# Sample attention: weights of the sixteen new keys applied directly to the resident V tile, replacing the per-pair V copies

A Trainium2 kernel in raw Bass, reviewed for correctness before it was run.

## The reference

~~~python
import math
import jax, jax.numpy as jnp
from jax import lax
import numpy as np
D_MODEL = 1024
BATCH = 1
SEQ = 512
DEPTH = 2
DEC_BATCH = 8
DEC_SEQ = 16
PAST_LEN = 1024
CHUNK = 64
Q_BLOCK = 128
N_A_LAYERS = max(1, DEPTH // 2)
N_B_LAYERS = DEPTH - N_A_LAYERS
DH_A = 64
H_A = D_MODEL // (2 * DH_A)
DV_A = 2 * DH_A
H_B = 16
DH_B = D_MODEL // H_B
D_FF = ((8 * D_MODEL + 3 * 256 - 1) // (3 * 256)) * 256
ROPE_THETA = 10000.0
EPS = 1e-6
kernel_name = 'yoco_diffattn_stickbreaking_stream_step'
def rms_norm(x, g):
    xf = x.astype(jnp.float32)
    y = xf * lax.rsqrt(jnp.mean(xf * xf, axis=-1, keepdims=True) + EPS)
    return (y * g.astype(jnp.float32)).astype(x.dtype)
def rope(x, pos):
    half = DH_A // 2
    inv = ROPE_THETA ** (-jnp.arange(half, dtype=jnp.float32) / half)
    ang = pos.astype(jnp.float32)[:, None] * inv[None, :]
    cos = jnp.cos(ang)[None, :, None, None, :]
    sin = jnp.sin(ang)[None, :, None, None, :]
    xf = x.astype(jnp.float32)
    x1, x2 = xf[..., :half], xf[..., half:]
    out = jnp.concatenate([x1 * cos - x2 * sin, x2 * cos + x1 * sin], axis=-1)
    return out.astype(x.dtype)
def diff_attention(q, k, v, lam, q_pos0):
    Tq, Tk = q.shape[1], k.shape[1]
    scale = DH_A ** -0.5
    outs = []
    for start in range(0, Tq, Q_BLOCK):
        stop = min(start + Q_BLOCK, Tq)
        last = q_pos0 + stop - 1
        k_end = min(Tk, (last // CHUNK + 1) * CHUNK)
        qb, kb, vb = q[:, start:stop], k[:, :k_end], v[:, :k_end]
        s = jnp.einsum('bqhcd,bkhcd->bhcqk', qb, kb).astype(jnp.float32) * scale
        q_chunk = (q_pos0 + jnp.arange(start, stop)) // CHUNK
        k_chunk = jnp.arange(k_end) // CHUNK
        mask = k_chunk[None, :] <= q_chunk[:, None]
        p = jax.nn.softmax(jnp.where(mask, s, -jnp.inf), axis=-1)
        w = p[:, :, 0] - lam * p[:, :, 1]
        outs.append(jnp.einsum('bhqk,bkhd->bqhd', w.astype(v.dtype), vb))
    return jnp.concatenate(outs, axis=1)
def stick_breaking_attention(q, k, v, q_pos0):
    Tq, Tk = q.shape[1], k.shape[1]
    scale = DH_B ** -0.5
    outs = []
    for start in range(0, Tq, Q_BLOCK):
        stop = min(start + Q_BLOCK, Tq)
        k_end = max(1, min(Tk, q_pos0 + stop - 1))
        qb, kb, vb = q[:, start:stop], k[:, :k_end], v[:, :k_end]
        z = jnp.einsum('bqhd,bkhd->bhqk', qb, kb).astype(jnp.float32) * scale
        q_pos = q_pos0 + jnp.arange(start, stop)
        mask = jnp.arange(k_end)[None, :] < q_pos[:, None]
        log_1m = jnp.where(mask, jax.nn.log_sigmoid(-z), 0.0)
        suffix = lax.cumsum(log_1m, axis=3, reverse=True) - log_1m
        a = jnp.where(mask, jnp.exp(jax.nn.log_sigmoid(z) + suffix), 0.0)
        outs.append(jnp.einsum('bhqk,bkhd->bqhd', a.astype(v.dtype), vb))
    return jnp.concatenate(outs, axis=1)
def swiglu(h, w_gate_up, w_down):
    gu = h @ w_gate_up
    g, u = gu[..., :D_FF], gu[..., D_FF:]
    return (jax.nn.silu(g) * u) @ w_down
def diff_attn_layer(h, past_k, past_v, pos0, w_qkv, g_q, g_k, lam_p, g_sub, w_o, lam_init):
    B, T, _ = h.shape
    nqk = H_A * 2 * DH_A
    qkv = h @ w_qkv
    q = qkv[..., :nqk].reshape(B, T, H_A, 2, DH_A)
    k = qkv[..., nqk:2 * nqk].reshape(B, T, H_A, 2, DH_A)
    v = qkv[..., 2 * nqk:].reshape(B, T, H_A, DV_A)
    pos = pos0 + jnp.arange(T, dtype=jnp.int32)
    q = rope(rms_norm(q, g_q), pos)
    k = rope(rms_norm(k, g_k), pos)
    k_all = k if past_k is None else jnp.concatenate([past_k, k], axis=1)
    v_all = v if past_v is None else jnp.concatenate([past_v, v], axis=1)
    lp = lam_p.astype(jnp.float32)
    lam = jnp.exp(jnp.sum(lp[0] * lp[1])) - jnp.exp(jnp.sum(lp[2] * lp[3])) + lam_init
    o = diff_attention(q, k_all, v_all, lam, pos0)
    o = rms_norm(o, g_sub) * (1.0 - lam_init)
    return o.reshape(B, T, H_A * DV_A) @ w_o, k, v
def shared_kv(x, kv_norm_g, w_kv_s):
    B, T, _ = x.shape
    kv = rms_norm(x, kv_norm_g) @ w_kv_s
    k = kv[..., :H_B * DH_B].reshape(B, T, H_B, DH_B)
    v = kv[..., H_B * DH_B:].reshape(B, T, H_B, DH_B)
    return k, v
def stick_breaking_layer(h, k_all, v_all, pos0, w_q, w_o):
    B, T, _ = h.shape
    q = (h @ w_q).reshape(B, T, H_B, DH_B)
    o = stick_breaking_attention(q, k_all, v_all, pos0)
    return o.reshape(B, T, H_B * DH_B) @ w_o
def trunk(x, past_k_a, past_v_a, past_k_s, past_v_s, pos0,
          norm_mix_g, norm_ffn_g, w_qkv_a, q_norm_g_a, k_norm_g_a, lambda_a, subln_g_a, w_o_a,
          kv_norm_g, w_kv_s, w_q_b, w_o_b, w_gate_up, w_down):
    new_k_a, new_v_a = [], []
    k_s_new = v_s_new = k_s_all = v_s_all = None
    for i in range(DEPTH):
        h = rms_norm(x, norm_mix_g[i])
        if i < N_A_LAYERS:
            pk = None if past_k_a is None else past_k_a[i]
            pv = None if past_v_a is None else past_v_a[i]
            lam_init = 0.8 - 0.6 * math.exp(-0.3 * i)
            mix, nk, nv = diff_attn_layer(h, pk, pv, pos0, w_qkv_a[i], q_norm_g_a[i], k_norm_g_a[i],
                                          lambda_a[i], subln_g_a[i], w_o_a[i], lam_init)
            new_k_a.append(nk)
            new_v_a.append(nv)
        else:
            if i == N_A_LAYERS:
                k_s_new, v_s_new = shared_kv(x, kv_norm_g, w_kv_s)
                if past_k_s is None:
                    k_s_all, v_s_all = k_s_new, v_s_new
                else:
                    k_s_all = jnp.concatenate([past_k_s, k_s_new], axis=1)
                    v_s_all = jnp.concatenate([past_v_s, v_s_new], axis=1)
            j = i - N_A_LAYERS
            mix = stick_breaking_layer(h, k_s_all, v_s_all, pos0, w_q_b[j], w_o_b[j])
        x = x + mix
        x = x + swiglu(rms_norm(x, norm_ffn_g[i]), w_gate_up[i], w_down[i])
    return x, jnp.stack(new_k_a), jnp.stack(new_v_a), k_s_new, v_s_new
def setup_inputs(seed: int = 0) -> dict:
    key = jax.random.key(seed)
    ks = jax.random.split(key, 20)
    def nrm(k, shape, scale=1.0):
        return jax.random.normal(k, shape, jnp.float32) * scale
    qkv_cols = 2 * H_A * 2 * DH_A + H_A * DV_A
    return {
        'x_prompt': nrm(ks[0], (BATCH, SEQ, D_MODEL)),
        'x_sample': nrm(ks[1], (DEC_BATCH, DEC_SEQ, D_MODEL)),
        'cache_k_a': nrm(ks[2], (N_A_LAYERS, DEC_BATCH, PAST_LEN, H_A, 2, DH_A)),
        'cache_v_a': nrm(ks[3], (N_A_LAYERS, DEC_BATCH, PAST_LEN, H_A, DV_A)),
        'cache_k_s': nrm(ks[4], (DEC_BATCH, PAST_LEN, H_B, DH_B)),
        'cache_v_s': nrm(ks[5], (DEC_BATCH, PAST_LEN, H_B, DH_B)),
        'norm_mix_g': 1.0 + nrm(ks[6], (DEPTH, D_MODEL), 0.02),
        'norm_ffn_g': 1.0 + nrm(ks[7], (DEPTH, D_MODEL), 0.02),
        'w_qkv_a': nrm(ks[8], (N_A_LAYERS, D_MODEL, qkv_cols), D_MODEL ** -0.5),
        'q_norm_g_a': 1.0 + nrm(ks[9], (N_A_LAYERS, DH_A), 0.02),
        'k_norm_g_a': 1.0 + nrm(ks[10], (N_A_LAYERS, DH_A), 0.02),
        'lambda_a': nrm(ks[11], (N_A_LAYERS, 4, DH_A), 0.1),
        'subln_g_a': 1.0 + nrm(ks[12], (N_A_LAYERS, DV_A), 0.02),
        'w_o_a': nrm(ks[13], (N_A_LAYERS, H_A * DV_A, D_MODEL), (H_A * DV_A) ** -0.5),
        'kv_norm_g': 1.0 + nrm(ks[14], (D_MODEL,), 0.02),
        'w_kv_s': nrm(ks[15], (D_MODEL, 2 * H_B * DH_B), D_MODEL ** -0.5),
        'w_q_b': nrm(ks[16], (N_B_LAYERS, D_MODEL, H_B * DH_B), D_MODEL ** -0.5),
        'w_o_b': nrm(ks[17], (N_B_LAYERS, H_B * DH_B, D_MODEL), (H_B * DH_B) ** -0.5),
        'w_gate_up': nrm(ks[18], (DEPTH, D_MODEL, 2 * D_FF), D_MODEL ** -0.5),
        'w_down': nrm(ks[19], (DEPTH, D_FF, D_MODEL), D_FF ** -0.5),
    }
def reference(x_prompt, x_sample, cache_k_a, cache_v_a, cache_k_s, cache_v_s,
              norm_mix_g, norm_ffn_g, w_qkv_a, q_norm_g_a, k_norm_g_a, lambda_a, subln_g_a, w_o_a,
              kv_norm_g, w_kv_s, w_q_b, w_o_b, w_gate_up, w_down):
    weights = (norm_mix_g, norm_ffn_g, w_qkv_a, q_norm_g_a, k_norm_g_a, lambda_a, subln_g_a, w_o_a,
               kv_norm_g, w_kv_s, w_q_b, w_o_b, w_gate_up, w_down)
    y_prompt, k_a_prompt, v_a_prompt, k_s_prompt, v_s_prompt = trunk(
        x_prompt, None, None, None, None, 0, *weights)
    past_len = cache_k_s.shape[1]
    y_sample, k_a_sample, v_a_sample, k_s_sample, v_s_sample = trunk(
        x_sample, cache_k_a, cache_v_a, cache_k_s, cache_v_s, past_len, *weights)
    return (y_prompt, y_sample, k_a_prompt, v_a_prompt, k_s_prompt, v_s_prompt,
            k_a_sample, v_a_sample, k_s_sample, v_s_sample)
_drawn_inputs = setup_inputs
def setup_inputs(seed=0):
    import zlib
    import numpy as np
    out = dict(_drawn_inputs(seed))
    spreads = {}
    factors = {'norm_ffn_g': 3.348,
     'q_norm_g_a': 3.154,
     'subln_g_a': 4.008,
     'kv_norm_g': 8.28,
     'cache_k_s': 4.686}
    for name, (base, spread) in spreads.items():
        noise = np.random.default_rng([zlib.crc32(name.encode()), seed]).standard_normal(out[name].shape)
        drawn = base * np.exp(spread * noise) if base else spread * noise
        out[name] = __import__('jax').numpy.asarray(drawn.astype(out[name].dtype))
    for name, factor in factors.items():
        out[name] = (out[name] * factor).astype(out[name].dtype)
    return out
~~~

## The kernel before

This version passed the check below.

Parts that the change does not touch are left out, as marked.

~~~python
from contextlib import ExitStack
import numpy as np
import concourse.bass as bass
from concourse import mybir
F32 = mybir.dt.float32
F32R = mybir.dt.float32r
BF16 = mybir.dt.bfloat16
ALU = mybir.AluOpType
ACT = mybir.ActivationFunctionType
AX = mybir.AxisListType
P = 128
D = 1024
KT = D // P
SEQ, DEC_B, DEC_T, PAST = 512, 8, 16, 1024
TOK = SEQ + DEC_B * DEC_T
TT = TOK // P
HALF = TOK // 2
DH = 64
D_FF = ((8 * D + 3 * 256 - 1) // (3 * 256)) * 256
UC = 256
QB = SEQ // P
G = 2
KEYS = PAST + DEC_T
N_PAIRS = DEC_B * G
EPS = 1e-6
LAM_INIT = 0.2
SCALE = DH ** -0.5
NEG = -2.0 ** 100
CHUNKS = [8, 8, 6]
assert sum(CHUNKS) * P == D_FF
M_A, M_B, M_ID, M_S, M_N = np.cumsum([0, P, P, P, DEC_T]).tolist()
C_ID, C_SEL, C_A, C_B, C_COS, C_SIN, C_N = np.cumsum([0, P, 64, 1, 1, TT * 32, TT * 32]).tolist()
S_G, S_SUB, S_QK, S_LAM, S_N = np.cumsum([0, 5 * KT, 1, 2 * DH, 4 * DH]).tolist()
G_MIX0, G_FFN0, G_KV, G_MIX1, G_FFN1 = range(5)
class Chain:
    def __init__(self, eng, sem):
        self.eng, self.sem, self.n = eng, sem, 0
    def link(self, ins):
        ins.then_inc(self.sem, 1)
        self.n += 1
        self.eng.wait_ge(self.sem, self.n)
def program(nc, a_x, a_w, a_ka, a_va, a_ks, a_vs, a_masks, a_const, a_small, o_y, o_ka, o_va, o_ks, o_vs):
    with ExitStack() as ctx:
        def sem(name):
            return ctx.enter_context(nc.semaphore(name))
        def sb(stack, name, shape, dt=F32):
            return stack.enter_context(nc.sbuf_tensor(name, shape, dt))
# ... lines 48 to 76 left out
            sb(s, "pad_h2", [P, 4096])
            h2_hi = sb(s, "h2_hi", [P, KT, TOK], F32R)
            sb(s, "pad_o", [P, 4 * KT * UC + 2 * KT * TOK + KT * SEQ + 256])
            o_hi = sb(s, "o_hi", [P, KT, TOK], F32R)
            o_lo = sb(s, "o_lo", [P, KT, TOK], F32R)
        with ExitStack() as s:
            sb(s, "pad_w", [P, 4096 + KT * TOK])
            kv = [[sb(s, f"kv{i}{h}", [P, KT * UC]) for i in (1, 2)] for h in range(2)]
            pp = sb(s, "pp", [P, 2, 2, SEQ])
            pw = sb(s, "pw", [P, 2, 2, SEQ + 4])
            qs = sb(s, "qs", [P, 2, KT, 2 * DEC_T])
            osb = sb(s, "osb", [P, G, P])
            sel = sb(s, "sel", [P, 64])
            sb(s, "pad_a", [P, 144])
            wt = sb(s, "wt", [P, 2, 2 * QB, P])
            sp = sb(s, "sp", [P, G, KEYS])
            vnew = sb(s, "vnew", [P, G, 512])
            sb(s, "pad_qkv", [P, 2 * KT * SEQ + TT * D])
            swn = sb(s, "swn", [P, G, P])
            swt0 = sb(s, "swt0", [P, KT * P])
        with ExitStack() as s:
            sb(s, "pad_sub", [P, 4096 + KT * TOK + 4 * KT * UC + 4 * SEQ + SEQ + 4])
            sub_hi = sb(s, "sub_hi", [P, SEQ], F32R)
            sb(s, "pad_sub2", [P, SEQ + 8])
            sub_lo = sb(s, "sub_lo", [P, SEQ], F32R)
        with ExitStack() as s:
            up = sb(s, "up", [P, 2, TOK])
            p5 = sb(s, "p5", [P, 2, HALF])
            sb(s, "pad_up", [P, 128])
            sg = sb(s, "sg", [P, 2, TOK])
            p1 = sb(s, "p1", [P, 2, HALF])
            sb(s, "pad_sg", [P, 128])
# ... lines 109 to 135 left out
        ps = ctx.enter_context(nc.psum_tensor("ps", [P, 8, 512], F32))
        def sems(prefix, names):
            return {n: sem(f"{prefix}_{n}") for n in names.split()}
        loaded = sems("in", "const masks small w0 w1 w2 tile0 tile2 x0 x1 x2 x3 raw0 raw1")
# ... lines 140 to 158 left out
        UNITS = u0
# ... lines 160 to 194 left out
        def first_lo(dve, i):
            dve.wait_ge(*((piece["hi"], i + 1) if i < 3 else (hi_done, 1)))
            k = slice(2 * i, 2 * i + 2)
            nc.vector.tensor_tensor(w_lo[0][:, k, :], w_raw[:, 0, k, :], w_hi[0][:, k, :].bitcast(F32),
                                    ALU.subtract).then_inc(piece["lo"] if i < 3 else lo_done, 1)
        def settle(eng):
            eng.sem_inc(settled, 1)
        def mm3(out, s_hi, s_lo, m_hi, m_lo, first, last):
            nc.tensor.matmul(out, s_hi, m_hi, start=first, stop=False, skip_group_check=True)
            nc.tensor.matmul(out, s_hi, m_lo, start=False, stop=False, skip_group_check=True)
# ... lines 205 to 207 left out
        class Norm:
# ... lines 209 to 217 left out
            def hi(self, act, t, x_ready):
                act.wait_ge(*x_ready)
                nc.scalar.activation(h_hi[:, t, :], xT[:, t, :], ACT.Copy, scale=self.g(t)).then_inc(norm["hi"], 1)
            def lo(self, dve, t):
                dve.wait_ge(norm["hi"], self.n * KT + t + 1)
# ... lines 223 to 249 left out
            def root(self, act, bank):
                if self.cols:
# ... lines 252 to 254 left out
                    act.wait_ge(norm["cols"], 2 * self.col_n + 1)
                    nc.scalar.activation(rstd_col, rstd_col, ACT.Exp, scale=-0.5).then_inc(norm["cols"], 1)
                if self.rows:
                    act.wait_ge(norm["ms"], self.row_n + 1)
                    nc.scalar.activation(rstd_row.rearrange("p (h n) -> p h n", h=2), ps[:, bank:bank + 2, 0:HALF],
                                         ACT.Ln, bias=eps, scale=1.0 / D).then_inc(norm["ln"], 1)
                    act.wait_ge(norm["ln"], self.row_n + 1)
                    nc.scalar.activation(rstd_row, rstd_row, ACT.Exp, scale=-0.5).then_inc(norm["rstd"], 1)
        mix = sems("mix", "f d s hi lo sq sum")
        class PairNorm(Norm):
# ... lines 265 to 273 left out
            def pair_act(self, act, p, between=None):
                m, e, o = self.i * 4 + p, xT[:, 2 * p, :], xT[:, 2 * p + 1, :]
                ge, go = self.g(2 * p), self.g(2 * p + 1)
                act.wait_ge(*self.x(p, 0))
                nc.scalar.activation(ha_hi[:, p, :], e[:, 0:HALF], ACT.Copy, scale=ge).then_inc(mix["hi"], 1)
                if m > 0:
                    act.wait_ge(mix["lo"], 4 * m)
                nc.scalar.activation(f11[:, :], e[:, 0:HALF], ACT.Copy, scale=ge).then_inc(mix["f"], 1)
                act.wait_ge(mix["d"], m + 1)
                nc.scalar.activation(hd_hi[:, p, :], fd[:, :], ACT.Copy, scale=ge).then_inc(mix["hi"], 1)
                self.square(act, 2 * p)
                act.wait_ge(*self.x(p, 1))
                nc.scalar.activation(f22[:, :], o[:, HALF:TOK], ACT.Copy, scale=go).then_inc(mix["f"], 1)
                nc.scalar.activation(ho_hi[:, p, :], o, ACT.Copy, scale=go).then_inc(mix["hi"], 1)
                if between is not None:
                    between()
# ... lines 290 to 305 left out
            def odd_dve(self, dve, p):
# ... lines 307 to 320 left out
                nc.vector.tensor_tensor(hs_lo[:, :, p, :], fs[:, :, :], hs_hi[:, :, p, :].bitcast(F32),
                                        ALU.subtract).then_inc(mix["lo"], 1)
            def difference(self, pool, p):
                m, e = self.i * 4 + p, xT[:, 2 * p, :]
                pool.wait_ge(*self.x(p, 0))
# ... lines 326 to 373 left out
        NH = TT * UC // DH
# ... lines 375 to 539 left out
        N_F = sum(CHUNKS)
# ... lines 541 to 660 left out
        def ffn_act(act, f, nm, hook):
# ... lines 662 to 673 left out
            for c, n, g, d, v in chunks(f):
# ... lines 675 to 712 left out
                else:
                    residual_act(act, d, lambda a: split_hi(a, d, 4, 0), hook, (prod, 7 * (v + n)))
        def ffn_pool(pool, f, nm):
            def gate_half(v, s):
                pool.wait_ge(ff["c21"], v + 1)
                nc.gpsimd.tensor_tensor(sg[:, s, HALF:TOK], sg[:, s, HALF:TOK], rstd_row[:, HALF:TOK], ALU.mult)\
                    .then_inc(ff["g1"], 1)
            def up_half(v, s):
                pool.wait_ge(ff["u3"], v + 1)
                pool.wait_ge(ff["p5"], v + 1)
                nc.gpsimd.tensor_tensor(up[:, s, HALF:TOK], up[:, s, HALF:TOK], p5[:, s, :], ALU.add)\
                    .then_inc(ff["c22"], 1)
# ... lines 725 to 728 left out
            for c, n, g, d, v in chunks(f):
                for j in range(n):
                    if c == 0 and j == 1:
                        pool.wait_ge(*nm.rooted)
                    if j > 0:
                        gate_half(v + j - 1, 1 - j % 2)
# ... lines 735 to 861 left out
        ring = {"x0": x_flat[:, 0:2048], "x1": x_flat[:, 2048:4096],
                "work0": work_flat[:, 0:2048], "work1": work_flat[:, 2048:4096],
                "extra": extra[:, :], "raw1": w_raw[:, 1, :, :].rearrange("p k c -> p (k c)"),
                "w_hi0": kv[0][0][:, :], "w_lo0": kv[1][0][:, :], "w_hi1": kv[0][1][:, :], "w_lo1": kv[1][1][:, :]}
        RING_A = "x0 x1 extra work0 work1 raw1 w_hi0 w_lo0 w_hi1 w_lo1".split()
        RING_B = "x0 x1 extra raw1 w_hi0 w_lo0 work0 work1 w_hi1 w_lo1".split()
        cache_order = [("k", 0)]
        for n in range(N_PAIRS):
            cache_order += [("k", n + 1), ("v", n)] if n + 1 < N_PAIRS else [("v", n)]
        cache_order = [(kind, n, h) for kind, n in cache_order for h in range(2)]
        swt = [swt0[:, :].rearrange("p (k c) -> p k c", k=KT),
               work_flat[:, 4096:5120].rearrange("p (k c) -> p k c", k=KT)]
        sw = rows_flat[:, 0:KEYS + 4]
        STEPS = KT * QB
        B_T, B_O, B_PT, B_PS, B_PV = 2, 3, 4, 5, 7
        landing = sems("ring", "r0 r1 r2 r3 r4 r5 r6 r7 r8 r9 n0 n1")
        class Attention:
            def __init__(self, layer, ka, va):
                self.b = layer == "B"
                self.ring = RING_B if self.b else RING_A
                self.ka, self.va = ka, va
                self.s = sems("t" + layer, "nz kused vused "
                              "ps px pw pt pe pv po q s x w0 w1 w2 wev wn wne pvs oev otr o hi his lo los" +
                              (" pu pz u p" if self.b else " pm nm rl sq sh sl ms ln rstd y"))
                self.s.update(landing)
                self.past = 2 * N_PAIRS // 4 if self.b else 0
                self.z = ps[:, 0:3, :].rearrange("p b c -> p (b c)")[:, 0:KEYS]
                self.p = self.s["p" if self.b else "x"]
                self.maps = 2 if self.b else 1
                self.place = {o: i % len(self.ring) for i, o in enumerate(cache_order)}
                self.before = {o: [x for x in cache_order[:i] if self.place[x] == self.place[o]]
                               for i, o in enumerate(cache_order)}
            def piece(self, kind, n, h):
                r = self.place[kind, n, h]
                earlier = len(range(r, len(cache_order), len(RING_A))) if self.b else 0
                return ring[self.ring[r]], (self.s[f"r{r}"], 16 * (earlier + len(self.before[kind, n, h]) + 1))
            def last_used(self, name):
                kind, n, h = [x for x in cache_order if self.ring[self.place[x]] == name][-1]
                return self.s[kind + "used"], 2 * n + h + 1
            @staticmethod
            def rows(t):
                return slice(32 * t, 32 * t + 32)
            @staticmethod
            def wait(eng, which, value):
                if value > 0:
                    eng.wait_ge(which, value)
            def loads(self, sp_, part, free):
                s = self.s
                for o in cache_order[part]:
                    kind, n, h = o
                    if self.before[o]:
                        k0, m, h0 = self.before[o][-1]
                        sp_.wait_ge(s[k0 + "used"], 2 * m + h0 + 1)
                    else:
                        for w in free.get(self.ring[self.place[o]], ()):
                            sp_.wait_ge(*w)
                    dst, (landed, _) = self.piece(kind, n, h)
                    src = self.ka[2 * n + h, :, :] if kind == "k" else self.va[n, :, h * 2048:(h + 1) * 2048]
                    sp_.dma_start(dst, src).then_inc(landed, 16)
            def pool(self, pool, begin):
                s = self.s
                for w in begin:
                    pool.wait_ge(*w)
                nc.gpsimd.memset(swn[:, :, :], 0.0).then_inc(s["nz"], 1)
                nc.gpsimd.memset(vnew[:, :, :], 0.0).then_inc(s["nz"], 1)
                pool.wait_ge(s["nz"], 2)
                for n in range(N_PAIRS):
                    b, g = divmod(n, G)
                    self.wait(pool, s["pvs"], n - 1)
                    settle(pool)
                    nc.gpsimd.dma_start(vnew[0:DEC_T, g, :],
                                        v5[b * DEC_T:(b + 1) * DEC_T, QB, g * 512:(g + 1) * 512])\
                        .then_inc(s[f"n{g}"], 16)
            def rounds(self, k):
                t, i = divmod(k, QB)
                return t * 6 + (0, 1, 2, 4)[i] if self.b else k
            def blocks(self, k, r):
                n = k % QB + 1
                return [(c, j) for c in range(self.maps) for j in range(n)][4 * r:4 * r + 4]
            def pe_ps(self, k):
                pe, s = nc.tensor, self.s
                t, i = divmod(k, QB)
                n = (i + 1) * P
                self.wait(pe, s["pz" if self.b else "px"], k)
                for c in range(2):
                    d = slice(c * DH, (c + 1) * DH)
                    nc.tensor.matmul(ps[:, B_PS + c, 0:n], qkp[d, t, i * P:(i + 1) * P], qkp[d, KT + t, 0:n],
                                     start=True, stop=False, skip_group_check=True)
# ... lines 950 to 954 left out
            def pe_pt(self, k, r):
                pe, s = nc.tensor, self.s
                if r == 0:
                    pe.wait_ge(s["pw"], k + 1)
                self.wait(pe, s["pe"], self.rounds(k) + r)
                for e, (c, j) in enumerate(self.blocks(k, r)):
                    src = (pp if self.b else pw)[:, k % 2, c, j * P:(j + 1) * P]
                    last = nc.tensor.transpose(ps[:, B_PT, e * P:(e + 1) * P], src, ident)
                last.then_inc(s["pt"], 1)
            def pe_pv(self, k):
# ... lines 965 to 967 left out
                if i == 0:
                    self.wait(pe, s["po"], t)
                q = slice(i * P, (i + 1) * P)
                m = P // self.maps
# ... lines 972 to 978 left out
            def pe_s(self, n, part=range(2)):
# ... lines 980 to 982 left out
                if 0 in part:
                    pe.wait_ge(s["q"], self.queries(n))
                    self.wait(pe, s["x"], n)
                if self.b and n == 0:
                    pe.wait_ge(kq["qev"], KT - 1)
# ... lines 988 to 995 left out
                if 1 not in part:
                    return
                self.wait(pe, s["wne"], n)
                if not self.b:
                    self.wait(pe, s["ln"], self.sub_before(n))
                elif n == 0:
                    pe.wait_ge(kq["qev"], KT)
# ... lines 1003 to 1005 left out
                                            qks[:, KT + 4 * g + t, b * DEC_T:(b + 1) * DEC_T], start=True,
                                            stop=not self.b, skip_group_check=True)
                    if self.b:
                        last = nc.tensor.matmul(out, ident[:, 0:32], new_mask[:, :],
                                                start=False, stop=True, skip_group_check=True)
                last.then_inc(s["s"], 1)
            def pe_w1(self, n):
                pe, s, g = nc.tensor, self.s, n % G
                pe.wait_ge(self.p, n + 1)
                for k in range(4):
                    last = nc.tensor.transpose(ps[:, B_T, k * P:(k + 1) * P], sp[:, g, k * P:(k + 1) * P], ident)
                last.then_inc(s["w1"], 1)
            def pe_wn(self, n):
                s, g = self.s, n % G
                self.wait(nc.tensor, s["oev"], n)
                nc.tensor.transpose(ps[0:DEC_T, B_O, 2 * P:3 * P], sp[:, g, PAST:KEYS], ident).then_inc(s["w0"], 1)
            def pe_w2(self, n):
                pe, s, g = nc.tensor, self.s, n % G
                pe.wait_ge(s["wev"], n + 1)
                for k in range(4):
                    last = nc.tensor.transpose(ps[:, B_T, k * P:(k + 1) * P], sp[:, g, (4 + k) * P:(5 + k) * P], ident)
                last.then_inc(s["w2"], 1)
            def pe_v(self, n, part=range(2)):
                pe, s = nc.tensor, self.s
                b, g = divmod(n, G)
                if 0 in part:
                    pe.wait_ge(s["wn"], n + 1)
                    pe.wait_ge(s["wne"], n + 1)
                    self.wait(pe, s["o"], n)
                if n == 0:
                    pe.wait_ge(s["nz"], 2)
                for h in part:
                    vh, landed = self.piece("v", n, h)
                    vh = vh.rearrange("p (k c) -> p k c", k=4)
                    pe.wait_ge(*landed)
                    for k in range(4):
                        for t in range(4):
                            last = nc.tensor.matmul(ps[self.rows(t), B_O, 0:P], swt[g][:, 4 * h + k, self.rows(t)],
                                                    vh[:, k, t * P:(t + 1) * P], start=h == 0 and k == 0, stop=False,
                                                    skip_group_check=True)
                    last.then_inc(s["vused"], 1)
                if 1 not in part:
                    return
                pe.wait_ge(s[f"n{g}"], 16 * (self.past + b + 1))
                for t in range(4):
                    last = nc.tensor.matmul(ps[self.rows(t), B_O, 0:P], swn[:, g, self.rows(t)],
                                            vnew[:, g, t * P:(t + 1) * P], start=False, stop=True,
                                            skip_group_check=True)
                last.then_inc(s["pvs"], 1)
            def pe_o(self, n):
                s, g = self.s, n % G
                nc.tensor.wait_ge(s["oev"], n + 1)
                if self.b:
                    last = nc.tensor.transpose(ps[:, B_O, P:2 * P], osb[:, g, :], ident)
                else:
                    last = nc.tensor.matmul(ps[:, B_O, P:P + 64], osb[:, g, :], sel[:, :], start=True, stop=True,
                                            skip_group_check=True)
                last.then_inc(s["otr"], 1)
            def pe_a(self, pe):
                self.pe_ps(0)
                self.pe_s(0)
                for n in range(N_PAIRS):
# ... lines 1068 to 1124 left out
            def act_px(self, k):
                act, s, p, n = nc.scalar, self.s, k % 2, (k % QB + 1) * P
                if self.b:
                    act.wait_ge(s["ps"], k + 1)
                    z = ps[:, B_PS:B_PS + 2, 0:n]
                    self.wait(act, s["pw"], k - 1)
                    nc.scalar.activation(self.odds(k, n), z, ACT.Sigmoid, scale=-1.0).then_inc(s["pu"], 1)
                    self.wait(act, s["pt"], self.rounds(k - 1))
                    nc.scalar.activation(pp[:, p, :, 0:n], z, ACT.Sigmoid).then_inc(s["pz"], 1)
                else:
                    act.wait_ge(s["pm"], k + 1)
                    self.wait(act, s["pw"], k - 1)
                    for c in range(2):
                        last = nc.scalar.activation(pp[:, p, c, 0:n], ps[:, B_PS + c, 0:n], ACT.Exp,
# ... lines 1139 to 1143 left out
            def act_pt(self, k, r):
                act, s = nc.scalar, self.s
                act.wait_ge(s["pt"], self.rounds(k) + r + 1)
                if r == 0:
                    self.wait(act, s["pv"], k - 1)
                n = len(self.blocks(k, r))
                nc.scalar.activation(wt[:, k % 2, 4 * r:4 * r + n, :].rearrange("p b q -> p (b q)"),
                                     ps[:, B_PT, 0:n * P], ACT.Copy).then_inc(s["pe"], 1)
            def act_po(self, t):
                act, s = nc.scalar, self.s
                act.wait_ge(s["pv"], QB * (t + 1))
                nc.scalar.activation(qkp[:, t, :], ps[:, B_PV, :], ACT.Copy).then_inc(s["po"], 1)
            def act_sx(self, n):
                act, s, g = nc.scalar, self.s, n % G
                if self.b:
                    act.wait_ge(s["s"], n + 1)
                    self.wait(act, s["p"], n)
                    nc.scalar.activation(sw[:, 0:KEYS], self.z, ACT.Sigmoid, scale=-1.0).then_inc(s["u"], 1)
                    self.wait(act, s["w2"], n - 1)
                    nc.scalar.activation(sp[:, g, :], self.z, ACT.Sigmoid).then_inc(s["x"], 1)
                else:
                    act.wait_ge(s["nm"], n + 1)
                    nc.scalar.activation(sp[:, g, :], self.z, ACT.Exp, bias=st[:, 16 + g:17 + g], scale=-1.0,
                                         accum_out=st[:, 18 + g:19 + g]).then_inc(s["x"], 1)
            def act_w1(self, n):
                s = self.s
                nc.scalar.wait_ge(s["w1"], n + 1)
                nc.scalar.activation(swt[n % G][:, 0:4, :].rearrange("p k c -> p (k c)"), ps[:, B_T, :], ACT.Copy)\
                    .then_inc(s["wev"], 1)
            def act_w2(self, n):
                s = self.s
                nc.scalar.wait_ge(s["w2"], n + 1)
                nc.scalar.activation(swt[n % G][:, 4:8, :].rearrange("p k c -> p (k c)"), ps[:, B_T, :], ACT.Copy)\
                    .then_inc(s["wne"], 1)
            def act_osb(self, n):
                act, s, g = nc.scalar, self.s, n % G
                act.wait_ge(s["pvs"], n + 1)
                if self.b:
                    last = nc.scalar.activation(osb[:, g, :], ps[:, B_O, 0:P], ACT.Copy)
# ... lines 1183 to 1190 left out
            def act_his(self, g):
                t = slice(4 * g, 4 * g + 4)
                nc.scalar.activation(o_hi[:, t, SEQ:TOK], qks[:, t, :], ACT.Copy).then_inc(self.s["his"], 1)
            def act_a(self, act, begin, first, stored):
                for w in begin:
                    act.wait_ge(*w)
# ... lines 1197 to 1237 left out
                self.act_his(1)
            def act_b(self, act, first, stored):
                self.act_px(0)
                self.act_sx(0)
# ... lines 1242 to 1278 left out
            def dve_pm(self, ch, k):
                s, p, n = self.s, k % 2, (k % QB + 1) * P
                nc.vector.wait_ge(s["ps"], k + 1)
                self.wait(nc.vector, s["px"], k - 1)
                nc.vector.tensor_reduce(st[:, 8 + 2 * p:10 + 2 * p], ps[:, B_PS:B_PS + 2, 0:n], AX.X, ALU.min)\
                    .then_inc(s["pm"], 1)
            def dve_comb(self, ch, k):
                s, p, n = self.s, k % 2, (k % QB + 1) * P
                nc.vector.wait_ge(s["px"], k + 1)
                self.wait(nc.vector, s["pt"], k - 1)
                l, r = st[:, 12 + 2 * p:14 + 2 * p], st[:, 56 + 2 * p:58 + 2 * p]
                w = pw[:, p, 0, 0:n]
# ... lines 1291 to 1306 left out
            def dve_q(self, b, tiles=slice(0, KT)):
                s = self.s
                self.wait(nc.vector, s["s"], 2 * b - 2)
                new = slice(b * DEC_T, (b + 1) * DEC_T)
                for c in range(2):
# ... lines 1312 to 1315 left out
            def dve_sm(self, n):
                s, g = self.s, n % G
                nc.vector.wait_ge(s["s"], n + 1)
                nc.vector.tensor_reduce(st[:, 16 + g:17 + g], self.z, AX.X, ALU.min).then_inc(s["nm"], 1)
            def dve_rl(self, n):
                s, g = self.s, n % G
                nc.vector.wait_ge(s["x"], n + 1)
                self.wait(nc.vector, s["oev"], n - 1)
                nc.vector.reciprocal(st[:, 20 + g:21 + g], st[:, 18 + g:19 + g]).then_inc(s["rl"], 1)
            def dve_sprod(self, ch, n):
                s, g = self.s, n % G
                nc.vector.wait_ge(s["u"], n + 1)
                x = sw[:, 0:KEYS][:, ::-1]
                ch.link(nc.vector.tensor_tensor_scan(x, x, x, 1.0, ALU.mult, ALU.min))
                nc.vector.wait_ge(s["x"], n + 1)
                nc.vector.tensor_tensor(sp[:, g, :], sp[:, g, :], sw[:, 1:KEYS + 1], ALU.mult).then_inc(s["p"], 1)
            def dve_wn(self, n):
                s, g = self.s, n % G
                nc.vector.wait_ge(s["w0"], n + 1)
                if n == 0:
                    nc.vector.wait_ge(s["nz"], 2)
                nc.vector.tensor_copy(swn[0:DEC_T, g, :], ps[0:DEC_T, B_O, 2 * P:3 * P]).then_inc(s["wn"], 1)
            def dve_w2(self, n):
                s = self.s
                nc.vector.wait_ge(s["w2"], n + 1)
                nc.vector.tensor_copy(swt[n % G][:, 4:8, :].rearrange("p k c -> p (k c)"), ps[:, B_T, :])\
                    .then_inc(s["wne"], 1)
            def dve_o(self, n):
                b, g = divmod(n, G)
                nc.vector.wait_ge(self.s["otr"], n + 1)
                dst = qks[:, 4 * g:4 * g + 4, b * DEC_T:(b + 1) * DEC_T]
                if self.b:
                    o = ps[:, B_O, P:2 * P].rearrange("p (t c q) -> p t c q", t=4, c=2)
                    nc.vector.tensor_scalar(dst[0:DH], o[0:DH, :, 0, :], 1.0, None, ALU.mult)
                    last = nc.vector.tensor_scalar(dst[DH:P], o[DH:P, :, 1, :], 1.0, None, ALU.mult)
                else:
                    o = ps[:, B_O, P:P + 64].rearrange("p (t q) -> p t q", t=4)
# ... lines 1353 to 1365 left out
            def sample_ready(self, k):
                return self.s["los"], 1 if k < KT // 2 else 2
            def dve_a(self, dve, ch, begin, first, stored):
                s = self.s
                for w in begin:
# ... lines 1371 to 1414 left out
            def dve_b_begin(self, dve, ch):
# ... lines 1416 to 1419 left out
                self.dve_prod(ch, 0)
            def dve_b(self, dve, ch, first, stored):
                dve.wait_ge(kq["qev"], KT)
                nc.vector.memset(sw[:, KEYS:KEYS + 4], 1.0)
# ... lines 1424 to 1464 left out
            def sub_sq(self, r):
# ... lines 1466 to 1470 left out
                if r not in (7, 9):
                    self.wait(act, s["ms"], min(r, 7))
                nc.scalar.activation(self.sub_buf(r)[:, 0, :], self.sub_x(r), ACT.Square).then_inc(s["sq"], 1)
            def sub_high(self, r):
# ... lines 1475 to 1494 left out
            def sub_ln(self, r):
                act, s = nc.scalar, self.s
                act.wait_ge(s["ms"], r + 1)
                if r not in (7, 9):
                    self.wait(act, s["y"], min(r, 7))
                rms = self.sub_buf(r)[:, 1, :]
                nc.scalar.activation(rms, self.sub_ps(r), ACT.Ln, bias=eps, scale=1.0 / P).then_inc(s["ln"], 1)
                act.wait_ge(s["ln"], r + 1)
                nc.scalar.activation(rms, rms, ACT.Exp, scale=-0.5).then_inc(s["rstd"], 1)
            def sub_y(self, r):
                s, x = self.s, self.sub_x(r)
# ... lines 1506 to 1510 left out
        def kq_pe(pe, ph, ev, m_hi, m_lo, h_ready, ready=(), mid=None, ahead=None, frees0=((), ())):
            for j in range(4):
# ... lines 1513 to 1516 left out
                feature_unit(pe, ph, j, j % 2, m_hi, m_lo, KT, (0, 2), frees, ready if first else (),
                             h_ready=h_ready if first else None, mid=mid if first else None)
        def kq_dve(dve, ph, ev, tile0, scale, last, ahead=None, rooted=None):
            row = rstd_row.rearrange("p (a c) -> p a c", a=1)
            for j in range(4):
# ... lines 1522 to 1542 left out
        def _(sp_):
# ... lines 1544 to 1566 left out
            load(1, 1)
            sp_.dma_start(const[:, :], a_const).then_inc(loaded["const"], 16)
            sp_.dma_start(v5[:, 0, 0:M_N], a_masks).then_inc(loaded["masks"], 16)
            u_a, u_b = units["oa"][0], units["ob"][0]
            load_units(2, 4)
# ... lines 1572 to 1610 left out
        @block.gpsimd
        def _(pool):
            for j in range(4, 8):
                pool.wait_ge(qk["rot"], j + 1)
                settle(pool)
                nc.gpsimd.dma_start(o_ka[:, (j - 4) * UC:(j - 3) * UC].rearrange("(t p) c -> p t c", p=P), rot)\
                    .then_inc(qk["stored"], 16)
            for j in range(4):
                pool.wait_ge(qk["ev"], (5 + j // 2) * TT)
                settle(pool)
                nc.gpsimd.dma_start(o_va[:, j * UC:(j + 1) * UC].rearrange("(t p) c -> p t c", p=P),
                                    v5[:, :, j * UC:(j + 1) * UC]).then_inc(qk["vstored"], 16)
            ta.pool(pool, [(mm, tiles_before("oa", 0))])
            ffn_pool(pool, 0, norms["ffn0"])
            pool.wait_ge(kq["kev"], KT)
            nc.gpsimd.dma_start(o_ks[:, :, 0:SEQ], qkp[:, KT:2 * KT, :]).then_inc(kq["stored"], 16)
            nc.gpsimd.dma_start(o_ks[:, :, SEQ:TOK], qks[:, KT:2 * KT, :]).then_inc(kq["stored"], 16)
            pool.wait_ge(kq["vev"], 2 * TT)
            nc.gpsimd.dma_start(o_vs.rearrange("(t p) c -> p t c", p=P), v5[:, :, :]).then_inc(kq["stored"], 16)
            tb.pool(pool, [(mm, tiles_before("ob", 0))])
            ffn_pool(pool, 1, norms["ffn1"])
        @block.scalar
        def _(act):
# ... lines 1634 to 1649 left out
            nc.scalar.activation(ones_r[:, :], ones[:, :], ACT.Copy)
            nc.scalar.activation(new_mask[:, :], v5[:, 0, M_S:M_N], ACT.Copy).then_inc(setup["const"], 1)
            split_hi(act, "qkv", 2, 0)
            first.root(act, 5)
            act.wait_ge(setup["lam"], 1)
            nc.scalar.activation(st[:, 4:6], st[:, 4:6], ACT.Exp).then_inc(setup["lam"], 1)
            act.wait_ge(norm["cols"], 2)
            token_evac(act, "qkv", 0, lambda t: stage[:, t, :], qk["ev"])
# ... lines 1658 to 1698 left out
        def _(dve):
# ... lines 1700 to 1717 left out
            ch.link(nc.vector.tensor_tensor(tmp, l4[:, :, 0, :], l4[:, :, 1, :], ALU.mult))
            nc.vector.tensor_reduce(st[:, 4:6], tmp, AX.X, ALU.add).then_inc(setup["lam"], 1)
            dve.wait_ge(loaded["const"], 16)
            dve.wait_ge(setup["small"], 1)
            cos = const[:, C_COS:C_SIN].rearrange("p (t d) -> p t d", t=TT)
# ... lines 1723 to 1762 left out
        def _(pe):
            first_unit(pe, norms["mix0"].ready)
            token_unit(pe, "qkv", 1, qk["ev"], between=lambda t: norms["mix0"].pe(pe, 5) if t == 1 else None)
            pe.wait_ge(loaded["const"], 16)
            for j in range(2, 12):
                token_unit(pe, "qkv", j, qk["ev"])
# ... lines 1769 to 1771 left out
            pe.wait_ge(qk["ev"], 6 * TT)
            pe.wait_ge(setup["const"], 1)
            ta.pe_a(pe)
            output_pe(pe, "oa", 0, ta.prompt_ready, ta.sample_ready, lambda: ta.sub_pe(9))
# ... lines 1776 to 1780 left out
            kq_pe(pe, "qb", kq["qev"], h2_hi, h_lo, (mix1["lo"], 0),
                  frees0=[[(kq["vev"], TT + 2)], [(kq["vev"], TT + 4)]],
                  ahead=lambda: tb.pe_ps(0))
            tb.pe_b(pe)
            output_pe(pe, "ob", X_F0, tb.prompt_ready, tb.sample_ready)
            ffn_pe(pe, 1, X_OB, norms["ffn1"])
def constants():
    m, c = np.zeros((P, M_N), np.float32), np.zeros((P, C_N), np.float32)
    r = np.arange(P)
    q = r % DEC_T
    m[:, M_ID:M_ID + P] = c[:, C_ID:C_ID + P] = np.eye(P)
    m[:, M_A:M_A + P] = np.where(r[None, :] // 64 <= r[:, None] // 64, 0.0, -NEG)
    m[:, M_B:M_B + P] = np.where(r[None, :] < r[:, None], 0.0, NEG)
    m[:, M_S:M_S + DEC_T] = np.where(np.arange(DEC_T)[None, :] < q[:, None], 0.0, NEG)
    c[r, C_SEL + r // 32 * DEC_T + q] = 1.0
    c[:, C_A] = r // DEC_T % 2 == 0
    c[:, C_B] = -(r // DEC_T % 2 == 1).astype(np.float32)
    pos = np.arange(SEQ + P).reshape(TT, P)
    pos[-1] = PAST + np.arange(P) % DEC_T
    inv = np.float32(10000.0) ** (-np.arange(32, dtype=np.float32) / np.float32(32))
    ang = pos.astype(np.float32).T[:, :, None] * inv
    c[:, C_COS:C_SIN] = np.cos(ang).reshape(P, -1)
    c[:, C_SIN:C_N] = np.sin(ang).reshape(P, -1)
    return m, c
def units_of(w):
    k, n = w.shape[0] // P, w.shape[1] // UC
    u = np.zeros((n, P, KT, UC), w.dtype)
    u[:, :, 0:k, :] = w.reshape(k, P, n, UC).transpose(2, 1, 0, 3)
    return u.reshape(n, P, KT * UC)
def wide_units_of(w):
    return w.reshape(2, KT // 2, P, -1, 2 * UC).transpose(3, 0, 2, 1, 4).reshape(-1, P, KT * UC)
# ... lines 1812 to 1815 left out
def kernel(x_prompt, x_sample, cache_k_a, cache_v_a, cache_k_s, cache_v_s, norm_mix_g, norm_ffn_g, w_qkv_a,
# ... lines 1817 to 1851 left out
    args = [nc.dram_tensor(n, a.shape, mybir.dt.from_np(a.dtype), kind="ExternalInput").ap()
            for n, a in ins.items()]
    args += [nc.dram_tensor(f"out_{n}", s, F32, kind="ExternalOutput").ap() for n, s in outs.items()]
# ... lines 1855 to 1865 left out
~~~

## The change

Each sample pair used to copy its sixteen new V rows by DMA into a zero-padded `vnew` buffer so that they lined up with transposed weights in partitions 0 to 15. The new version transposes a 128-column window of `sp` that starts at `PAST - n // G * DEC_T`, so the weights land on the partitions where that batch's rows already lie in `v5[:, QB, :]`. A one-hot column of `const` zeroes the other rows during evacuation. This removes sixteen small DMAs per layer, their semaphores and the `vnew` buffer.

~~~diff
--- before.py
+++ after.py
@@ -28,9 +28,9 @@
 NEG = -2.0 ** 100
 CHUNKS = [8, 8, 6]
 assert sum(CHUNKS) * P == D_FF
 M_A, M_B, M_ID, M_S, M_N = np.cumsum([0, P, P, P, DEC_T]).tolist()
-C_ID, C_SEL, C_A, C_B, C_COS, C_SIN, C_N = np.cumsum([0, P, 64, 1, 1, TT * 32, TT * 32]).tolist()
+C_ID, C_SEL, C_A, C_B, C_B0, C_COS, C_SIN, C_N = np.cumsum([0, P, 64, 1, 1, DEC_B, TT * 32, TT * 32]).tolist()
 S_G, S_SUB, S_QK, S_LAM, S_N = np.cumsum([0, 5 * KT, 1, 2 * DH, 4 * DH]).tolist()
 G_MIX0, G_FFN0, G_KV, G_MIX1, G_FFN1 = range(5)
 class Chain:
     def __init__(self, eng, sem):
@@ -88,10 +88,9 @@
             osb = sb(s, "osb", [P, G, P])
             sel = sb(s, "sel", [P, 64])
             sb(s, "pad_a", [P, 144])
             wt = sb(s, "wt", [P, 2, 2 * QB, P])
-            sp = sb(s, "sp", [P, G, KEYS])
-            vnew = sb(s, "vnew", [P, G, 512])
+            sp = sb(s, "sp", [P, G, PAST + P])
             sb(s, "pad_qkv", [P, 2 * KT * SEQ + TT * D])
             swn = sb(s, "swn", [P, G, P])
             swt0 = sb(s, "swt0", [P, KT * P])
         with ExitStack() as s:
@@ -873,9 +872,9 @@
                work_flat[:, 4096:5120].rearrange("p (k c) -> p k c", k=KT)]
         sw = rows_flat[:, 0:KEYS + 4]
         STEPS = KT * QB
         B_T, B_O, B_PT, B_PS, B_PV = 2, 3, 4, 5, 7
-        landing = sems("ring", "r0 r1 r2 r3 r4 r5 r6 r7 r8 r9 n0 n1")
+        landing = sems("ring", "r0 r1 r2 r3 r4 r5 r6 r7 r8 r9")
         class Attention:
             def __init__(self, layer, ka, va):
                 self.b = layer == "B"
                 self.ring = RING_B if self.b else RING_A
@@ -883,9 +882,8 @@
                 self.s = sems("t" + layer, "nz kused vused "
                               "ps px pw pt pe pv po q s x w0 w1 w2 wev wn wne pvs oev otr o hi his lo los" +
                               (" pu pz u p" if self.b else " pm nm rl sq sh sl ms ln rstd y"))
                 self.s.update(landing)
-                self.past = 2 * N_PAIRS // 4 if self.b else 0
                 self.z = ps[:, 0:3, :].rearrange("p b c -> p (b c)")[:, 0:KEYS]
                 self.p = self.s["p" if self.b else "x"]
                 self.maps = 2 if self.b else 1
                 self.place = {o: i % len(self.ring) for i, o in enumerate(cache_order)}
@@ -918,21 +916,11 @@
                     dst, (landed, _) = self.piece(kind, n, h)
                     src = self.ka[2 * n + h, :, :] if kind == "k" else self.va[n, :, h * 2048:(h + 1) * 2048]
                     sp_.dma_start(dst, src).then_inc(landed, 16)
             def pool(self, pool, begin):
-                s = self.s
                 for w in begin:
                     pool.wait_ge(*w)
-                nc.gpsimd.memset(swn[:, :, :], 0.0).then_inc(s["nz"], 1)
-                nc.gpsimd.memset(vnew[:, :, :], 0.0).then_inc(s["nz"], 1)
-                pool.wait_ge(s["nz"], 2)
-                for n in range(N_PAIRS):
-                    b, g = divmod(n, G)
-                    self.wait(pool, s["pvs"], n - 1)
-                    settle(pool)
-                    nc.gpsimd.dma_start(vnew[0:DEC_T, g, :],
-                                        v5[b * DEC_T:(b + 1) * DEC_T, QB, g * 512:(g + 1) * 512])\
-                        .then_inc(s[f"n{g}"], 16)
+                nc.gpsimd.memset(sp[:, :, KEYS:PAST + P], 0.0).then_inc(self.s["nz"], 1)
             def rounds(self, k):
                 t, i = divmod(k, QB)
                 return t * 6 + (0, 1, 2, 4)[i] if self.b else k
             def blocks(self, k, r):
@@ -1017,9 +1005,12 @@
                 last.then_inc(s["w1"], 1)
             def pe_wn(self, n):
                 s, g = self.s, n % G
                 self.wait(nc.tensor, s["oev"], n)
-                nc.tensor.transpose(ps[0:DEC_T, B_O, 2 * P:3 * P], sp[:, g, PAST:KEYS], ident).then_inc(s["w0"], 1)
+                if n == 0:
+                    nc.tensor.wait_ge(s["nz"], 1)
+                first = PAST - n // G * DEC_T
+                nc.tensor.transpose(ps[:, B_O, 2 * P:3 * P], sp[:, g, first:first + P], ident).then_inc(s["w0"], 1)
             def pe_w2(self, n):
                 pe, s, g = nc.tensor, self.s, n % G
                 pe.wait_ge(s["wev"], n + 1)
                 for k in range(4):
@@ -1031,10 +1022,8 @@
                 if 0 in part:
                     pe.wait_ge(s["wn"], n + 1)
                     pe.wait_ge(s["wne"], n + 1)
                     self.wait(pe, s["o"], n)
-                if n == 0:
-                    pe.wait_ge(s["nz"], 2)
                 for h in part:
                     vh, landed = self.piece("v", n, h)
                     vh = vh.rearrange("p (k c) -> p k c", k=4)
                     pe.wait_ge(*landed)
@@ -1045,12 +1034,11 @@
                                                     skip_group_check=True)
                     last.then_inc(s["vused"], 1)
                 if 1 not in part:
                     return
-                pe.wait_ge(s[f"n{g}"], 16 * (self.past + b + 1))
                 for t in range(4):
                     last = nc.tensor.matmul(ps[self.rows(t), B_O, 0:P], swn[:, g, self.rows(t)],
-                                            vnew[:, g, t * P:(t + 1) * P], start=False, stop=True,
+                                            v5[:, QB, g * 512 + t * P:g * 512 + (t + 1) * P], start=False, stop=True,
                                             skip_group_check=True)
                 last.then_inc(s["pvs"], 1)
             def pe_o(self, n):
                 s, g = self.s, n % G
@@ -1159,12 +1147,12 @@
                     act.wait_ge(s["s"], n + 1)
                     self.wait(act, s["p"], n)
                     nc.scalar.activation(sw[:, 0:KEYS], self.z, ACT.Sigmoid, scale=-1.0).then_inc(s["u"], 1)
                     self.wait(act, s["w2"], n - 1)
-                    nc.scalar.activation(sp[:, g, :], self.z, ACT.Sigmoid).then_inc(s["x"], 1)
+                    nc.scalar.activation(sp[:, g, 0:KEYS], self.z, ACT.Sigmoid).then_inc(s["x"], 1)
                 else:
                     act.wait_ge(s["nm"], n + 1)
-                    nc.scalar.activation(sp[:, g, :], self.z, ACT.Exp, bias=st[:, 16 + g:17 + g], scale=-1.0,
+                    nc.scalar.activation(sp[:, g, 0:KEYS], self.z, ACT.Exp, bias=st[:, 16 + g:17 + g], scale=-1.0,
                                          accum_out=st[:, 18 + g:19 + g]).then_inc(s["x"], 1)
             def act_w1(self, n):
                 s = self.s
                 nc.scalar.wait_ge(s["w1"], n + 1)
@@ -1327,15 +1315,14 @@
                 nc.vector.wait_ge(s["u"], n + 1)
                 x = sw[:, 0:KEYS][:, ::-1]
                 ch.link(nc.vector.tensor_tensor_scan(x, x, x, 1.0, ALU.mult, ALU.min))
                 nc.vector.wait_ge(s["x"], n + 1)
-                nc.vector.tensor_tensor(sp[:, g, :], sp[:, g, :], sw[:, 1:KEYS + 1], ALU.mult).then_inc(s["p"], 1)
+                nc.vector.tensor_tensor(sp[:, g, 0:KEYS], sp[:, g, 0:KEYS], sw[:, 1:KEYS + 1], ALU.mult).then_inc(s["p"], 1)
             def dve_wn(self, n):
                 s, g = self.s, n % G
                 nc.vector.wait_ge(s["w0"], n + 1)
-                if n == 0:
-                    nc.vector.wait_ge(s["nz"], 2)
-                nc.vector.tensor_copy(swn[0:DEC_T, g, :], ps[0:DEC_T, B_O, 2 * P:3 * P]).then_inc(s["wn"], 1)
+                own = const[:, C_B0 + n // G:C_B0 + n // G + 1]
+                nc.vector.tensor_scalar(swn[:, g, :], ps[:, B_O, 2 * P:3 * P], own, None, ALU.mult).then_inc(s["wn"], 1)
             def dve_w2(self, n):
                 s = self.s
                 nc.vector.wait_ge(s["w2"], n + 1)
                 nc.vector.tensor_copy(swt[n % G][:, 4:8, :].rearrange("p k c -> p (k c)"), ps[:, B_T, :])\
@@ -1792,8 +1779,9 @@
     m[:, M_A:M_A + P] = np.where(r[None, :] // 64 <= r[:, None] // 64, 0.0, -NEG)
     m[:, M_B:M_B + P] = np.where(r[None, :] < r[:, None], 0.0, NEG)
     m[:, M_S:M_S + DEC_T] = np.where(np.arange(DEC_T)[None, :] < q[:, None], 0.0, NEG)
     c[r, C_SEL + r // 32 * DEC_T + q] = 1.0
+    c[r, C_B0 + r // DEC_T] = 1.0
     c[:, C_A] = r // DEC_T % 2 == 0
     c[:, C_B] = -(r // DEC_T % 2 == 1).astype(np.float32)
     pos = np.arange(SEQ + P).reshape(TT, P)
     pos[-1] = PAST + np.arange(P) % DEC_T
~~~

## The check

The check is the build for the chip, then a run in the instruction-level simulator with its race detector on. The run must end, and the outputs must be finite and agree with the reference within bounds. The ways it can end:

A. it passes
B. a data race: two accesses to the same memory (SBUF, PSUM or DRAM) that nothing orders, a PSUM bank conflict among them
C. a semaphore race: a wait that different increments can meet, or an increment or clear that is not ordered with a wait and can change what the wait sees
D. deadlock or hang: instructions wait on each other for ever, whether the build finds the cycle, the simulator stops, or the run times out
E. NaN or inf turns up in an output or on the way
F. wrong values: finite, but they differ from the reference by more than the check allows
G. a read of memory that was never written or still holds another tile's data, or an access out of bounds
H. the build refuses the kernel: no space, an operand or instruction that the hardware rules do not allow, or a check of the builder such as low-precision accumulation
I. the chip stops the program with an error

## The review, before the run

**Window and mask: safe.** For batch b the window is columns 1024-16b to 1152-16b. New key j therefore lands on partition 16b+j, which is row 16b+j of `v5[:, QB]`. The last column is at most 1152, the new width of `sp`. `c[r, C_B0 + r // DEC_T] = 1.0` selects the same rows. Other rows hold finite past weights or zeroed pad, times 0.

**Pad: safe.** The `memset` of `sp[:, :, KEYS:PAST + P]` increments `nz` once per layer, and `pe_wn(0)` waits for 1. The `sp` writers are narrowed to `0:KEYS`, so the pad survives. `dve_wn` now writes all 128 rows of `swn`, so dropping its memset is sound.

**PSUM: no new hazard seen.** The transpose now covers four quadrants of `B_O` instead of one. `pe_wn(n)` still waits on `oev`, and `pe_v(n)` waits on `wn`, so no bits are cleared inside an open accumulation. Quadrant 0 already had these ordering needs.

**Semaphores: safe as far as shown.** `n0`, `n1` and `past` go together with their waits. The `settled` increments shrink, and no visible line waits on that semaphore.

**Layer B's last V evacuation.** Pool used to wait for `vev` 2*TT before its copies. PE now reads tile 4 itself. Its visible waits on `vev` itself reach only TT+4, so it relies on later increments, such as the `nz` that Pool sends after its wait for 2*TT. This is plausible.

**SBUF overlay: least trust.** The attention stack is laid over the other buffers by exact pad sizes. In fp32 columns before the change:
- `pad_w` ends at 9216 and the four `kv` buffers end at 17408.
- `pp` 2048, `pw` 2064, `qs` 512, `osb` 256, `sel` 64, `pad_a` 144, `wt` 2048, `sp` 2080 and `vnew` 1024 sum to exactly 10240 = 2*KT*TOK, ending at 27648.
- `pad_qkv`, 2*KT*SEQ + TT*D = 13312, then steps over 27648 to 40960, the size of `qkp` plus `v5`.
- `swn` and `swt0` take 40960 to 42240.

The `o_hi`/`o_lo` stack confirms this. Its pad contains the same 4*KT*UC + 2*KT*TOK, and it also ends at 42240. Its start at 32000 clears the query half of `qkp`, so `v5` comes second, at 35840 to 40960.

After the change `sp` is 2304 and `vnew` is gone, so the sum is 9440. `pad_qkv` is unchanged and starts 800 columns early, ending at 40160. `swn` becomes 40160 to 40416 and `swt0` 40416 to 41440. Tile 4 of `v5` is 39936 to 40960. So `swn` covers `v5[:, QB, 224:480]`, and `swt0` covers `v5[:, QB, 480:1024]` and spills past it.

Consequences:
- `dve_wn(0)` and `act_w1(0)` overwrite the V rows that `pe_v` now reads as `v5[:, QB, g * 512 + t * P:...]`. Most of the 1024 columns become attention weights, finite but wrong.
- The `o_va` stores read all of `v5` on the Pool queue and signal `qk["vstored"]`. The `o_vs` store signals `kq["stored"]`. The old layout needed those waits only before `o_hi`/`o_lo` overwrote `v5`, which fits the `stored` argument separate from `begin`. The first `swn`/`swt0` writes depend on PE transposes, which do not depend on the stores. DMA read and engine write of the same bytes are then unordered.
- `pe_v(1)` reads columns 512 to 1024, while `act_w1(2)` writes `swt0` over them. Their order depends on PE program order that is not shown.

The overlap alone spoils the values. The race detector should object first, at the store of `v5` against the first `swn` or `swt0` write. If a hidden early wait on the stores exists, the failure is wrong values instead. An 800-column filler after `sp` would restore the layout.

Chances: A 4, B 54, C 1, D 2, E 1, F 35, G 2, H 1, I 0.

Forecast: B

## The result

The version read memory that it had not written, or went out of bounds.

~~~text
RuntimeError: Attempt to read data for sbuf tensor v5 (id: 26) accessed memory that's potentially conflicting with
  - swt0 (line 47, 
~~~

## The repair

A later version passed the same check. Against the failing version:

~~~diff
--- before.py
+++ after.py
@@ -84,18 +84,19 @@
             kv = [[sb(s, f"kv{i}{h}", [P, KT * UC]) for i in (1, 2)] for h in range(2)]
             pp = sb(s, "pp", [P, 2, 2, SEQ])
             pw = sb(s, "pw", [P, 2, 2, SEQ + 4])
             qs = sb(s, "qs", [P, 2, KT, 2 * DEC_T])
             osb = sb(s, "osb", [P, G, P])
             sel = sb(s, "sel", [P, 64])
             sb(s, "pad_a", [P, 144])
             wt = sb(s, "wt", [P, 2, 2 * QB, P])
             sp = sb(s, "sp", [P, G, PAST + P])
+            sb(s, "pad_v", [P, G * (512 - P + DEC_T)])
             sb(s, "pad_qkv", [P, 2 * KT * SEQ + TT * D])
             swn = sb(s, "swn", [P, G, P])
             swt0 = sb(s, "swt0", [P, KT * P])
         with ExitStack() as s:
             sb(s, "pad_sub", [P, 4096 + KT * TOK + 4 * KT * UC + 4 * SEQ + SEQ + 4])
             sub_hi = sb(s, "sub_hi", [P, SEQ], F32R)
             sb(s, "pad_sub2", [P, SEQ + 8])
             sub_lo = sb(s, "sub_lo", [P, SEQ], F32R)
         with ExitStack() as s:
~~~

## Why

**The fault.** The change edits an SBUF overlay whose addresses are kept by sizes alone. It widens `sp` to `sb(s, "sp", [P, G, PAST + P])` and deletes `vnew`, but leaves `sb(s, "pad_qkv", [P, 2 * KT * SEQ + TT * D])` as it was. That pad exists to step over buffers that other stacks keep at the same addresses, so what precedes it must keep its total.

**Arithmetic, in fp32 columns per partition.** Deleting `vnew` takes away 2 × 512 = 1024. Widening `sp` from 1040 to 1152 adds 2 × 112 = 224. Everything after `sp` therefore starts 800 columns earlier.

With the sizes shown, `pad_qkv` ran from 27648 to 40960 before the change and runs from 26848 to 40160 after it. `swn` becomes 40160–40416 and `swt0` becomes 40416–41440.

The declaration of `v5` is left out. Its place is inferred from the size of `pad_qkv` and from the `o_hi`/`o_lo` stack: 35840–40960, with tile `QB` at 39936–40960. On that layout `swn` lies on columns 224–480 of `v5[:, QB, :]`. `swt0` lies on columns 480–1024 and runs 480 columns further.

**The message.** `act_w1` on an even pair writes `swt[0][:, 0:4, :]`, which is `swt0`, and so puts attention weights into bytes that `v5` still needs. A later read through `v5` meets bytes that another tensor has written. The simulator refuses it: `sbuf tensor v5 (id: 26) accessed memory that's potentially conflicting with` … `swt0`.

**Which read.** The text is cut off and does not say. In `pe_v(0)` the new operand `v5[:, QB, g * 512 + t * P:...]` with t=1 covers columns 128–256. On the inferred layout that meets `swn` alone, at 224–256. It comes after `dve_wn(0)`, because `pe_v` waits on `wn`.

A message that opens with `swt0` therefore fits an earlier, wider read better. An example is an `o_va` store of columns 512–768 or 768–1024, not yet issued when `act_w1(0)` wrote. The entries after the cut, the order of the list, and the exact instruction and layer are not settled.

**The repair.** One line is added: `sb(s, "pad_v", [P, G * (512 - P + DEC_T)])`. It is 2 × (512 − 128 + 16) = 800 columns and stands ahead of `pad_qkv`. `swn` goes back to 40960 and `swt0` to 41216–42240, past `v5` on the inferred layout.

This is a cure and does not merely quiet the check, because the weights and the V rows no longer share bytes. Nothing else changed and the check then passed. The shifted window, the one-hot column, the `nz` wait, the wider PSUM transpose and the dropped semaphores were therefore not the cause and stand as written.

## On a chip

Yes, it would do harm. The weights written through `swn` and `swt0` would replace V values that `pe_v` then multiplies, giving finite but wrong sample outputs, and a V store still in flight could write weights to DRAM. This rests on the code and the inferred address of `v5`; no run on a chip is shown.

## The review in hindsight

The review named the cause but chose another letter. It computed the 800-column shift, placed `swn` and `swt0` on `v5[:, QB, 224:480]` and `v5[:, QB, 480:1024]`, and proposed "An 800-column filler after `sp`", which is the repair.

The step that went wrong is "The race detector should object first, at the store of `v5` against the first `swn` or `swt0` write." It weighed only a race against wrong values and gave G a chance of 2. It never asked what happens when a read through one tensor's name meets bytes written through another's.

The shown code contains such a read, and it is ordered. `dve_wn(0)` writes `swn`, `pe_v(0)` waits with `pe.wait_ge(s["wn"], n + 1)`, and its t=1 matmul reads `v5` columns 128–256, which on the inferred layout hold `swn` bytes at 224–256. No race is needed there, and the values never reach a comparison once the simulator refuses the read.

The store it suspected may still be the failing access. Even so, the report was about a conflicting tensor, not about missing order.

## What to carry to other kernels

Where buffers are overlaid by pads of exact size, adding, removing or resizing any one of them moves everything declared after it in that stack. Sum the columns before and after the change, and compare each later buffer with whatever else lives at its new addresses. When two live tensors do overlap, expect this simulator to refuse most reads through one name of bytes written through the other, where the two accesses are ordered. Semaphores that order the two accesses do not put the lost data back.
